# A change to a kernel

A Trainium2 kernel in raw Bass. Each change is traced through the code before it is run; then its result is given, and at the end why.

## The inputs

From the reference program:

~~~python
D_MODEL = 2048
BATCH = 1
SEQ = 256
DEPTH = 1
POOL_WIDTH = 1024
POOL_GROUPS = 4
POOL_WINDOWS = (2, 4, 8, 16)
POOL_GROUP_DIM = POOL_WIDTH // POOL_GROUPS
CONF_WIDTH = 1024
CONF_KERNEL = 31
SCONV_WIDTH = 1024
SCONV_KERNEL = 3
N_BRANCH = 3
OFF_POOL = POOL_WIDTH
OFF_CONF = OFF_POOL + 2 * CONF_WIDTH
OFF_SCONV = OFF_CONF + 3 * SCONV_WIDTH
D_IN = OFF_SCONV + N_BRANCH * D_MODEL
D_FF = 5504
FFN_KERNEL = 3
EPS = 1e-6
DEPTH_2 = 2
GRID_W = 64
CTX_LEN = 256
HD = 64
H_A = 8
D_A = H_A * HD
H_B = 12
HKV_B = 4
D_B = H_B * HD
KV_B = HKV_B * HD
H_C = 6
NOPE_C = 128
ROPE_DIM = 64
QK_C = NOPE_C + ROPE_DIM
V_C = 128
D_C = H_C * V_C
Q_LORA = 768
KV_LORA = 512
D_MIX = D_A + D_B + D_C
N_IN = 3 * D_A + D_B + 2 * KV_B + Q_LORA + KV_LORA + ROPE_DIM + D_MIX
NA_ROWS = 8
NA_COLS = 16
SW_WINDOW = 128
SW_BLOCK = 128
Q_BLOCK = 128
ROPE_BASE = 10000.0
ADA_SCALE = 0.5
NEG_INF = -1e30
_drawn_inputs = setup_inputs
def setup_inputs(seed=0):
    out = dict(first_inputs(seed))
    for name, value in second_inputs(seed + 1).items():
        if name != "x":
            out[name + "_2"] = value
    return out
def setup_inputs(seed=0):
    import zlib
    import numpy as np
    out = dict(_drawn_inputs(seed))
    spreads = {}
    factors = {'gate_b': 8.0,
     'pool_scale': 2.673,
     'conf_conv_b': 4.894,
     'conf_ln_g': 3.374,
     'conf_ln_b': 8.0,
     'ctx_2': 3.242,
     'norm_w_2': 8.0,
     'b_ada_2': 8.0,
     'qn_a_2': 8.0,
     'kn_a_2': 8.0,
     'rpb_a_2': 8.0,
     'qn_b_2': 8.0,
     'kn_b_2': 8.0,
     'sink_b_2': 8.0,
     'qa_norm_2': 8.0,
     'kva_norm_2': 8.0,
     'w_qb_2': 4.386,
     'qn_c_2': 8.0,
     'kn_c_2': 8.0}
    for name, (base, spread) in spreads.items():
        noise = np.random.default_rng([zlib.crc32(name.encode()), seed]).standard_normal(out[name].shape)
        drawn = base * np.exp(spread * noise) if base else spread * noise
        out[name] = __import__('jax').numpy.asarray(drawn.astype(out[name].dtype))
    for name, factor in factors.items():
        out[name] = (out[name] * factor).astype(out[name].dtype)
    return out
~~~

## The kernel

This version passes the check below. Parts that the changes do not touch are left out, as marked.

~~~python
from contextlib import ExitStack
import numpy as np
import concourse.bass as bass
from concourse import mybir
F32 = mybir.dt.float32
F32R = mybir.dt.float32r
ALU = mybir.AluOpType
ACT = mybir.ActivationFunctionType
AX_X = mybir.AxisListType.X
P = 128
D = 2048
S = 256
KD = D // P
# ... lines 14 to 21 left out
AHEAD = 3
# ... lines 23 to 32 left out
FF_GROUPS = FF_CH // FF_GROUP
# ... lines 34 to 49 left out
def weave(quarters, mods, before=0, lags=(0, 1, 2)):
    out, pos, cpos, a, n = [], 0, 0, 0, len(quarters)
    out = [dict(pre=[], mods=[], rows=[], fold=[], add=[]) for _ in range(n)]
    for t, (nq, m) in list(enumerate(zip(quarters, mods), 0)):
        if t == 0 and before:
            for _ in range(before):
                out[0]["pre"].append((pos, a))
                if a % 8 == 7:
                    for lag, what in zip(lags, ("rows", "fold", "add")):
                        out[min(lag, n - 1)][what].append(a // 8)
                pos, a = pos + 1, a + 1
        out[t].update(pos=pos, cpos=cpos, nq=nq)
        pos += nq
        cpos += nq
        for _ in range(m):
            out[t]["mods"].append((pos, a))
            if a % 8 == 7:
                for lag, what in zip(lags, ("rows", "fold", "add")):
                    out[min(t + 1 + lag, n - 1)][what].append(a // 8)
            pos, a = pos + 1, a + 1
    assert a % 8 == 0
    return out
# ... lines 72 to 80 stand in the diff
Z_MODS = [0, Z_BEFORE]
OUT_BLOCK = FF_GROUPS * FFN_BLOCKS
Z_BLOCK = OUT_BLOCK + sum(MOD_OUT) // 8
assert Z_BLOCK + Z_BEFORE // 8 == ADA_BLOCKS
PHASES = [("conf", 32, 16), ("sconv", 48, 24), ("pool", 16, 8), ("mix", 2, 8),
          ("br_c", 48, 32), ("br_a", 48, 32), ("br_b", 48, 32), ("wo", 32, 16),
          ("ffn_rest", 4 * FF_REST + 16, 2 * FF_REST + 16), ("ffn", FFN_Q * FF_GROUPS, 32 * FF_GROUPS)]
for _l in range(LAYERS):
    _n = Z_SPLIT[_l]
    PHASES += [(f"z{_l}", 2 * _n[0] + Z_MODS[_l], _n[0]), (f"a{_l}", 24, 12), (f"za{_l}", 2 * _n[1], _n[1]),
               (f"b{_l}", 20, 10), (f"zb{_l}", 2 * _n[2], _n[2]), (f"c{_l}", 22, 11), (f"kvb{_l}", 12, 12),
               (f"qb{_l}", 9, 9), (f"out{_l}", 32 + (0 if _l else sum(MOD_OUT)), 16)]
Q0, T0 = {}, {}
_q = _t = 0
for _name, _nq, _nt in PHASES:
    Q0[_name], T0[_name] = _q, _t
    _q, _t = _q + _nq, _t + _nt
NQ = _q
def _banks():
    banks, free, last = [], [], {}
    for name, _, nt in PHASES:
        for t in range(nt):
# ... lines 103 to 110 left out
for _l in range(LAYERS):
    CHUNKS.update({Q0[f"kvb{_l}"] + _i: KV_LORA // P for _i in range(12)})
    CHUNKS.update({Q0[f"qb{_l}"] + _i: Q_LORA // P for _i in range(9)})
CHUNKS.update({Q0["ffn_rest"] + 4 * FF_REST + _i: FF_REST for _i in range(16)})
def _converted():
    of = []
    for name, nq, _ in PHASES:
        own = set()
        if name == "ffn":
            own = {FFN_Q * g + pos for g in range(FF_GROUPS) for e in FFN_WEAVE for pos, _ in e["mods"]}
        elif name in ("z0", "z1"):
            l = int(name[1])
            own = {pos for e in Z_WEAVE[l] for pos, _ in e["pre"] + e["mods"]}
        elif name == "out0":
            own = {pos for e in OUT_WEAVE for pos, _ in e["mods"]}
        of += [Q0[name] + k for k in range(nq) if k not in own]
# ... lines 127 to 129 left out
C0 = {name: next(c for c, s in enumerate(SQ) if s >= Q0[name]) for name, _, _ in PHASES}
# ... lines 131 to 154 left out
for _l in range(LAYERS):
    STAGES += [f"{_s}{_l}" for _s in ("gains", "a", "b", "c")] + ["out0"] * (_l == 0)
STAGES.remove("gains1")
STAGES.insert(STAGES.index("out0"), "gains1")
# ... lines 159 to 172 left out
def build(nc, stream, xT, ctxT, params, consts, natten, out):
# ... lines 174 to 195 left out
    X = sb("X", [KD, 2 * S], F32, "x")
# ... lines 197 to 209 left out
    ada_t = sb("ada_t", [2, 96], F32, "small", o); o += 96 * 2 * 4
# ... lines 211 to 247 left out
    with ExitStack() as ctx:
        psum = ctx.enter_context(nc.psum_tensor("psum", [P, 8, 512], F32))
        def sem(name):
            return ctx.enter_context(nc.semaphore(name))
# ... lines 252 to 280 left out
        rows_ready = sem("rows_ready")
# ... lines 282 to 310 left out
        x_tile = sem("x_tile")
        rsq_ready = sem("rsq_ready")
        rsq_used = sem("rsq_used")
# ... lines 314 to 332 left out
        def xjob(name, gname, goff, after, cat):
            srcs = [whole(X[:, k, 0:S]) for k in range(KD)]
            if cat:
                pieces = [(X[:, k, 0:S], [(0, S, pv(gname, goff + k), None)], hcat, k) for k in range(KD)]
                job(name, srcs, D, S, cat=pieces, after=after)
            else:
                job(name, srcs, D, S, scale=[(X[:, k, 0:S], pv(gname, goff + k), 0, P) for k in range(KD)],
# ... lines 340 to 404 left out
        def projections(name, l):
# ... lines 406 to 417 left out
            if name in "ab":
                nt = 12 if name == "a" else 10
                nq_, nv_ = (4, 4) if name == "a" else (6, 2)
                for t in range(nt):
                    tiles_.append((Q0[f"{name}{l}"] + 2 * t, 2, 8, hcat, 0, w if t < nq_ else 2 * S, qkv, t))
# ... lines 423 to 425 left out
            else:
                for t in range(11):
                    tiles_.append((Q0[f"c{l}"] + 2 * t, 2, 8, hcat, 0, 2 * S if t < 5 else w, qkv, t + 6 if t < 5 else t - 5))
                for t in range(12):
                    tiles_.append((Q0[f"kvb{l}"] + t, 1, 4, ckvcat, 0, 2 * S, cqk if t < 6 else qkv, KN + t if t < 6 else t - 6))
                for t in range(9):
                    tiles_.append((Q0[f"qb{l}"] + t, 1, 6, hcat, 10, w, cqk, QROPE + t // 3 if t % 3 == 0 else 2 * (t // 3) + t % 3 - 1))
# ... lines 433 to 495 left out
        def pair_of(l, kind, c, qt):
# ... lines 497 to 502 left out
            if kind == "a":
                u.update(qk=[[(qkv[r, c, q0:q0 + P], qkv[r, 4 + c, k0:k0 + nk]) for r in halves_]], v=[P * c, P * c + HD],
                         nv=HD, y=X[:, c, q0:q0 + P])
# ... lines 506 to 508 left out
            elif kind == "b":
                t = c // 3
                u.update(qk=[[(qkv[r, c, q0:q0 + P], qkv[r, 6 + t, k0:k0 + nk]) for r in halves_]], v=[P * t, P * t + HD],
                         nv=HD, y=X[:, 4 + c, q0:q0 + P], sink=H_B * l + B_ORDER[2 * c])
# ... lines 513 to 515 left out
            else:
                u.update(qk=[[(cqk[:, 2 * c + a, q0:q0 + P], cqk[:, KN + 2 * c + a, k0:k0 + nk]) for a in range(2)],
                             [(cqk[r, QROPE + c, q0:q0 + P], cqk[r, KR + c, k0:k0 + nk]) for r in halves_]],
                         v=[P * (2 * c), P * (2 * c + 1)], nv=P, y=X[:, 10 + 2 * c:12 + 2 * c, q0:q0 + P])
# ... lines 520 to 530 left out
        def beside(kind, l):
            n, slots = len(PAIRS_OF[f"{kind}{l}"]), 4 * Z_SPLIT[l]["ab".index(kind) + 1]
            at = {2 + p * (slots - 3) // (n + 1): p for p in range(n + 2)}
            assert len(at) == n + 2 and max(at) < slots
            z0 = sum(Z_SPLIT[l][:"ab".index(kind) + 1])
# ... lines 536 to 539 left out
        XT = {"wo": 0, "ffn": KD, "out0": 2 * KD, "out1": 3 * KD + 1}
        RS = {"wo": 0, "ctx": KD, "ffn": 2 * KD, "out0": 3 * KD}
        SIG = {"conf": 0, "sconv": 8, "br_c": 16, "br_a": 32, "br_b": 48, "ffn": 64, "z0": 64 + FF_CH, "z1": 64 + FF_CH + KD}
        Z_TILE = [[(name, t) for name, n in zip((f"z{l}", f"za{l}", f"zb{l}"), Z_SPLIT[l]) for t in range(n)]
# ... lines 544 to 546 left out
        def _(sp):
            sp.dma_start(par[:, :], params).then_inc(params_in, 16)
            sp.dma_start(X[:, :, 0:S], xT).then_inc(x_in, 16)
# ... lines 550 to 573 left out
            for a, b in done:
                sp.wait_ge(x_tile, XT["out1"] + b)
                sp.dma_start(out[:, a:b, :], X[:, a:b, 0:S]).then_inc(out_done, 16)
            sp.wait_ge(out_done, 16 * len(done))
        @block.scalar
        def _(act):
            def hi(c, d=0):
                if isinstance(d, int) and c + d >= NC:
                    return
                s = SQ[c]
                slot = s % SLOTS
                act.wait_ge(raw_in[slot], 16 * (s // SLOTS + 1) + 16 // SLOTS * d)
                act.wait_ge(weights_used, (SQ[c - HI_SLOTS] + SLOTS if c >= HI_SLOTS else HI_SLOTS + c) + d + 1)
                n = used(s, d)
                act.activation(whi[:, c % HI_SLOTS, 0:n], raw[:, slot, 0:n], ACT.Copy).then_inc(hi_ready, 1)
            def plain(name, nq, step, peel=0):
                def body(i):
                    for k in range(step):
                        hi(C0[name] + k + AHEAD, step * i)
# ... lines 593 to 631 left out
            def square(no, ring, d, srcs, scales):
                for m, (ap, scale) in enumerate(zip(srcs, scales)):
                    last = act.activation(rsq[:, ring, S * m:S * m + S], ap(), ACT.Square, scale=scale)
                last.then_inc(rsq_ready, 1)
            def pair(j, m):
# ... lines 637 to 640 left out
                for i in range(2):
                    k = 2 * m + i
                    act.activation(hfull[:, n % 2, i, :], scaled[:, n % 2, i, :], ACT.Identity,
                                   scale=gain[:, k, c:c + 1], bias=ada_t[:, c, 48 * l + k:48 * l + k + 1])
                act.drain()
# ... lines 646 to 648 left out
            for n in range(AHEAD):
                hi(n)
            act.wait_ge(x_in, 16)
            run_job(JOBS_OF["norm1"][0])
            def conf(i):
                for k in range(8):
                    s, d = Q0["conf"] + k, 8 * i
                    hi(C0["conf"] + k + AHEAD, d)
# ... lines 657 to 659 left out
            def sconv(i):
                for k in range(24):
                    s, d = Q0["sconv"] + k, 24 * i
                    hi(C0["sconv"] + k + AHEAD, d)
# ... lines 664 to 669 left out
            for k in range(16):
                hi(C0["pool"] + k + AHEAD)
                if k % 2 == 1:
                    piece(PIECE["pooled"] + k // 2, 0, thirdcat, k // 2, 0)
            for k in range(2):
                hi(C0["mix"] + k + AHEAD)
                for m in range(4):
                    piece(PIECE["mixed"] + 4 * k + m, 0, hcat, KB + 4 * k + m, S)
            def branch(name, r):
                def body(i):
                    for k in range(24):
                        s, d = Q0[name] + k, 24 * i
                        hi(C0[name] + k + AHEAD, d)
# ... lines 683 to 701 left out
            def y_hi(l, g):
# ... lines 703 to 706 left out
                act.activation(hcat[:, a:b, 0:chunks_w(l)], X[:, a:b, 0:chunks_w(l)], ACT.Copy).then_inc(ycat_hi, 1)
# ... lines 708 to 712 left out
            def wo(i):
                for k in range(8):
                    hi(C0["wo"] + k + AHEAD, 8 * i)
                    if k % 2 == 1:
                        t, d = k // 2, 4 * i
                        act.wait_ge(x_tile, XT["wo"] + t + d + 1)
                        act.wait_ge(rsq_used, RS["wo"] + t + d + 1)
                        act.activation(pick(hcat, 4 * i + t, 0, S), pick(X, 4 * i + t, 0, S), ACT.Identity,
                                       scale=pv("norm2_g", 4 * i + t)).then_inc(norm2_hi, 1)
                        square(RS["wo"] + t, t % 2, d, [lambda: pick(X, 4 * i + t, 0, S)], [1.0])
            repeat(act, 4, wo)
            def ffn(weave_, c0, cb, n, g=0, at_=None):
                for t, e in enumerate(weave_):
                    hi(c0 + e["cpos"] + AHEAD, FFN_Q * g)
# ... lines 727 to 734 left out
                    if e["nq"] == 2:
                        hi(c0 + e["cpos"] + 1 + AHEAD, FFN_Q * g)
                    if at_:
                        at_(t)
            def rest_extra(t):
                if t == 0:
                    root(JOBS_OF["norm2"][0])
                if t >= 2 * FF_REST:
                    k = t - 2 * FF_REST
                    act.wait_ge(ctx_in, 16)
                    act.wait_ge(rsq_used, RS["ctx"] + k + 1)
                    square(RS["ctx"] + k, k % 2, 0, [lambda: X[:, k, S:2 * S]], [1.0])
# ... lines 747 to 752 left out
            def finished(k):
                act.wait_ge(x_tile, XT["ffn"] + k + 1)
                act.wait_ge(rsq_used, RS["ffn"] + k + 1)
                square(RS["ffn"] + k, k % 2, 0, [lambda: X[:, k, 0:S]] * 2, [fin_gain[:, k:k + 1], 1.0])
            def last_extra(t):
                if t == 0:
                    act.wait_ge(vector_stage, STAGE["silu_c"])
                    act.activation(fin_gain[:, :], fin_gain[:, :], ACT.Sqrt)
                    act.drain()
# ... lines 762 to 769 left out
            def projected(name, l):
                tiles_, items = projections(name, l)
                first = T0[f"{name}{l}"]
                for u, (s, nq) in enumerate(t[0:2] for t in tiles_):
                    hi(SQ.index(s) + AHEAD)
                    for_heads(items[u], first, l)
                    if nq == 2:
                        hi(SQ.index(s) + 1 + AHEAD)
# ... lines 778 to 832 left out
                of_tile(ACT.Sigmoid, tmp, BANK[T0[name] + t], SQ[C0[name] + 2 * t + 1], 0, SIG[f"z{l}"] + z, 0,
                        width=chunks_w(l))
            def z_beside(kind, l, carry):
                name, us = f"z{kind}{l}", PAIRS_OF[f"{kind}{l}"]
                at = beside(kind, l)
                z0 = sum(Z_SPLIT[l][:"ab".index(kind) + 1])
                n = Z_SPLIT[l]["ab".index(kind) + 1]
                for s in range(4 * n):
                    p = at[s] if s in at else len(us) + 1
                    if s % 4 == 0 and s:
                        gate(l, z0 + s // 4 - 1)
                    if s % 2 == 0:
                        hi(C0[name] + s // 2 + AHEAD)
                    if s < len(carry):
                        for_heads(carry[s], T0[f"{kind}{l}"], l)
                    if p < len(us):
                        probabilities(us[p])
                    if 1 <= p <= len(us):
                        transposed(us[p - 1])
                gate(l, z0 + n - 1)
            for l in range(LAYERS):
# ... lines 854 to 868 stand in the diff
                        hi(C0[f"z{l}"] + e["cpos"] + AHEAD)
                    hi(C0[f"z{l}"] + e["cpos"] + 1 + AHEAD)
                    gate(l, t)
                    if l:
                        pair(JOBS_OF["hc1"][0], 2 * t)
                        pair(JOBS_OF["hc1"][0], 2 * t + 1)
                for kind in "ab":
                    z_beside(kind, l, projected(kind, l))
                carry = projected("c", l)
                us = PAIRS_OF[f"c{l}"]
                n = len(us)
                for p in range(n + 3):
                    if p < len(carry):
                        for_heads(carry[p], T0[f"c{l}"], l)
                    if 2 <= p < n + 2:
                        transposed(us[p - 2])
                    if p < n:
                        probabilities(us[p])
                    for g in {n: (0,), n + 1: (1, 2, 3), n + 2: (4, 5)}.get(p, ()):
                        y_hi(l, g)
                if l:
# ... lines 890 to 898 stand in the diff
                        square(RS["out0"] + t, t % 2, 0, [lambda: X[:, t, 0:S], lambda: X[:, t, S:2 * S]], [1.0, 1.0])
                    else:
                        square(RS["out0"] + t, t % 2, 0, [lambda: X[:, t, 0:S]], [1.0])
        @block.vector
        def _(vec):
            def fence():
                vec.drain()
            def stage(name):
                vec.drain().then_inc(vector_stage, 1)
            def lo(c, d=0, dc=None):
                if isinstance(d, int) and c + d >= NC:
                    return
                s = SQ[c]
                slot = s % SLOTS
                vec.wait_ge(hi_ready, c + (d if dc is None else dc) + 1)
                n = used(s, d)
                vec.tensor_tensor(wlo[:, slot, 0:n], raw[:, slot, 0:n], whi[:, c % HI_SLOTS, 0:n].bitcast(F32),
                                  ALU.subtract).then_inc(lo_ready, 1)
            def tile_done(s, d):
                vec.wait_ge(weights_used, s + d + SLOTS + 1)
            def axpy(dst, src, scalar):
                return vec.scalar_tensor_tensor(dst, src, scalar, dst, ALU.mult, ALU.add)
            def cat_lo_part(J, m):
# ... lines 922 to 924 left out
                for a, b, _, shift in parts:
# ... lines 926 to 928 left out
                    else:
                        last = vec.scalar_tensor_tensor(dst, tmp[:, n % 2, a:b], shift, h, ALU.add, ALU.subtract)
                last.then_inc(cat_lo, 1)
            def deviation(j):
# ... lines 933 to 935 left out
                vec.tensor_scalar(r, sum_of(j), 1.0 / J["n"], J["eps"], ALU.mult,
                                  ALU.add).then_inc(stat_ready, 1)
# ... lines 938 to 945 left out
            def cat_chunk(j, m):
                J = jobs[j]
                if m < len(J["cat"]):
# ... lines 949 to 955 left out
                    vec.drain().then_inc(cat_tmp, 1)
# ... lines 957 to 963 left out
            def pair(j, m):
                _, c = jobs[j]["pairs"]
                n = jobs[j]["pair0"] + m
                if m < KD // 2:
                    vec.wait_ge(h_hi, n + 1)
                    vec.tensor_tensor(scaled[:, n % 2, :, :], X[:, 2 * m:2 * m + 2, S * c:S * c + S],
                                      rst_of(j).unsqueeze(1).to_broadcast([P, 2, S]), ALU.mult)
                    vec.drain().then_inc(scaled_ready, 1)
# ... lines 972 to 976 left out
            def gains(l):
                for c in range(2):
                    vec.scalar_tensor_tensor(gain[:, :, c], ada_t[:, c, 48 * l + KD:48 * l + 2 * KD], 1.0,
                                             pv("norm_w", KD * l, KD), ALU.add, ALU.mult)
# ... lines 981 to 984 left out
                stage(f"gains{l}")
# ... lines 986 to 990 left out
            for n in range(AHEAD):
                lo(n)
            vec.wait_ge(x_in, 16)
            run_job(JOBS_OF["norm1"][0])
            def conf(i):
                for k in range(8):
                    s, d = Q0["conf"] + k, 8 * i
                    lo(C0["conf"] + k + AHEAD, d)
                    if k % 4 == 3:
# ... lines 1000 to 1003 left out
                        vec.drain().then_inc(sig_used, 1)
            repeat(vec, 4, conf)
            def taps(c, first, n):
                for t in range(first, min(first + n, CONF_K)):
                    wt = pv("conf_w", c * CONF_K + (CONF_K - 1 - t))
                    if t == 0:
                        vec.tensor_scalar(pick(conv, c, 0, S), pick(glu, c, 0, S), wt, pv("conf_b", c),
                                          ALU.mult, ALU.add)
# ... lines 1012 to 1014 left out
            def sconv(i):
                for k in range(24):
                    s, d = Q0["sconv"] + k, 24 * i
                    lo(C0["sconv"] + k + AHEAD, d)
                    c = k // 6
                    bank = (T0["sconv"] + k // 2) % BANKS
                    if k % 6 == 3:
                        no = SIG["sconv"] + c
                        tile_done(s, d)
# ... lines 1024 to 1026 left out
                        vec.drain().then_inc(sig_used, 1)
# ... lines 1028 to 1033 left out
                    if k % 6 == 5:
                        n = PIECE["sconv"] + c
                        tile_done(s, d)
# ... lines 1037 to 1039 left out
                        vec.drain().then_inc(piece_ready, 1)
            repeat(vec, 2, sconv)
            vec.memset(upad[:, :, 0:PADW], 0.0)
            for k in range(16):
                s = Q0["pool"] + k
                lo(C0["pool"] + k + AHEAD)
                if k % 2 == 1:
                    t = k // 2
                    n = PIECE["pooled"] + t
                    tile_done(s, 0)
                    vec.tensor_copy(upad[:, 0, PADW:], psum[:, (T0["pool"] + t) % BANKS, 0:S]).then_inc(psum_free, 1)
                    shift, m = 1, 0
                    while shift < POOL_WINDOWS[t // 2]:
                        fence()
                        vec.tensor_tensor(upad[:, m + 1, PADW:], upad[:, m, PADW:], upad[:, m, PADW - shift:PADW + S - shift],
                                          ALU.add)
# ... lines 1056 to 1063 left out
                    vec.drain().then_inc(piece_ready, 1)
            for k in range(2):
                s = Q0["mix"] + k
                lo(C0["mix"] + k + AHEAD)
                tile_done(s, 0)
                for m in range(4):
# ... lines 1070 to 1074 left out
                    vec.drain().then_inc(piece_ready, 1)
            def branch(name):
                def body(i):
                    for k in range(24):
                        s, d = Q0[name] + k, 24 * i
                        lo(C0[name] + k + AHEAD, d)
                        if k % 3 == 2:
                            t = k // 3
                            no = SIG[name] + t
                            acc = pick(X, 8 * i + t, S, 2 * S)
                            tile_done(s, d)
# ... lines 1086 to 1089 left out
                            vec.drain().then_inc(sig_used, 1)
                            if name == "br_c":
                                taps(POOL_CONV + i, 4 * t, 4)
                            elif name == "br_a":
                                vec.tensor_tensor(acc, acc, dst, ALU.add)
                            else:
                                n = PIECE["acc"] + t
                                vec.wait_ge(piece_lo, n + 8 * i + 1)
                                vec.tensor_tensor(tmp[:, n % 2, 0:S], acc, dst, ALU.add).then_inc(piece_ready, 1)
                repeat(vec, 2, body)
            branch("br_c")
            vec.drain().then_inc(conv_ready, 1)
# ... lines 1102 to 1108 left out
            stage("centered")
# ... lines 1110 to 1115 left out
            for k in range(KB):
                vec.wait_ge(ln_act, k + 1)
                vec.scalar_tensor_tensor(conv[:, k, :], conv[:, k, :], pv("ln_b", k), glu[:, k, :], ALU.add,
# ... lines 1119 to 1123 left out
            stage("third_cat")
            branch("br_b")
            def y_lo(l, g):
# ... lines 1127 to 1129 left out
                vec.tensor_tensor(hcat[:, a:b, 2 * S:2 * S + w], X[:, a:b, 0:w], hcat[:, a:b, 0:w].bitcast(F32),
                                  ALU.subtract).then_inc(ycat_lo, 1)
            def mean_squares(l, g):
# ... lines 1133 to 1148 left out
                vec.tensor_tensor(st, own, other, ALU.add).then_inc(col_used, 1)
                fence()
                vec.tensor_scalar(st, st, 1.0 / QK_C, EPS, ALU.mult, ALU.add).then_inc(mean_sq_ready, 1)
# ... lines 1152 to 1168 left out
            stage("acc_cat")
            def add_up(bank, j):
                xj = pick(X, j, 0, S)
                vec.tensor_tensor(xj, psum[:, bank, 0:S], xj, ALU.add).then_inc(psum_free, 1)
            def add_to_x(bank, j):
                add_up(bank, j)
                vec.drain().then_inc(x_tile, 1)
# ... lines 1176 to 1182 left out
            vec.tensor_scalar(fin_gain[:, :], fin_gain[:, :], EPS, None, ALU.add)
            stage("silu_c")
            def wo(i):
                for k in range(8):
                    s, d = Q0["wo"] + k, 8 * i
                    if k % 2 == 0:
                        lo(C0["wo"] + k + AHEAD, d)
                        continue
                    j = 4 * i + k // 2
                    tile_done(s, d)
                    add_to_x((T0["wo"] + k // 2) % BANKS, j)
                    lo(C0["wo"] + k + AHEAD, d)
                    vec.wait_ge(norm2_hi, 4 * i + (k // 2 + 1))
                    vec.scalar_tensor_tensor(pick(hcat, j, 2 * S, 3 * S), pick(X, j, 0, S), pv("norm2_g", j),
# ... lines 1197 to 1199 left out
            def mod_rows(e, last, d):
                for b in e["rows"]:
                    tile_done(last, d)
                    vec.tensor_copy(arow[:, b % 2, :], psum[:, 4 + b % 2, :])
                    vec.drain().then_inc(rows_ready, 1)
            def mod_add(e, block0):
                for b in e["add"]:
                    vec.wait_ge(fold_ready, block0 + b + 1)
                    for c in range(2):
                        j = 4 * block0 + 4 * b
                        dst = ada_t[:, c, j:j + 4] if isinstance(j, int) else ada_t[:, c, bass.ds(j, 4)]
                        vec.tensor_tensor(dst, psum[:, 6, 8 * (b % 2):8 * (b % 2) + 8].rearrange("p (j c) -> p j c", c=2)[:, :, c],
                                          pv("b_ada", j, 4), ALU.add)
            def ffn(weave_, c0, q0, t0, cb, block0, n, g=0, at_=None):
                d = FFN_Q * g
                for t, e in enumerate(weave_):
                    for k in range(e["nq"]):
                        lo(c0 + e["cpos"] + k + AHEAD, d, FFN_C * g)
                    if at_:
                        at_(t)
                    s = q0 + e["pos"] + e["nq"] - 1
                    tile_done(s, d)
                    if t < 2 * n:
# ... lines 1223 to 1233 left out
                        if v == 0:
                            vec.drain().then_inc(gate_ready, 1)
                        else:
# ... lines 1237 to 1241 left out
                            vec.drain().then_inc(sig_used, 1)
# ... lines 1243 to 1249 left out
                    mod_add(e, FFN_BLOCKS * g + block0)
# ... lines 1251 to 1264 left out
            ffn(REST_WEAVE, C0["ffn_rest"], Q0["ffn_rest"], T0["ffn_rest"], 0, 0, FF_REST, at_=rest_extra)
            repeat(vec, FF_LOOP, lambda g: ffn(FFN_WEAVE, C0["ffn"], Q0["ffn"], T0["ffn"], FF_REST, 0, FF_GROUP, g))
            for g in range(FF_LOOP, FF_GROUPS):
                ffn(FFN_WEAVE, C0["ffn"] + FFN_C * g, Q0["ffn"] + FFN_Q * g, T0["ffn"] + 32 * g,
                    FF_REST + FF_GROUP * g, FFN_BLOCKS * g, FF_GROUP, at_=ctx_extra if g == FF_LOOP else last_extra)
            stage("x_ffn")
            def projected(name, l):
                tiles_, items = projections(name, l)
                for u, (s, nq) in enumerate(t[0:2] for t in tiles_):
                    lo(SQ.index(s) + AHEAD)
                    for_heads(items[u], l)
                    if nq == 2:
                        lo(SQ.index(s) + 1 + AHEAD)
                    w, dst, j = tiles_[u][5:8]
                    tile_done(s + nq - 1, 0)
                    ps = psum[:, BANK[T0[f"{name}{l}"] + u], 0:w]
                    if name == "c" and u >= 23 and (u - 23) % 3 == 0:
                        vec.wait_ge(csq_ready, CSQS * l + 7 + u - 23 + 1)
                        vec.tensor_scalar(dst[:, j, 0:w], ps, pv("qn_cr", l), None, ALU.mult).then_inc(psum_free, 1)
                        vec.drain().then_inc(rope_in, 1)
# ... lines 1285 to 1287 left out
            def for_heads(todo, l):
                for it in todo:
                    if it[0] == "fin":
                        deviation(it[1])
                        if jobs[it[1]]["roped"]:
                            vec.drain().then_inc(rope_in, 1)
                    elif it[0] == "kpe":
                        vec.tensor_tensor(qk_weight, pv("kn_cn", l), pv("qn_cn", l), ALU.mult)
                        vec.tensor_scalar(cqk[:, KR, :], qkv[:, 10, :], pv("kn_cr", l), None, ALU.mult)
                        vec.drain().then_inc(rope_in, 1)
                    elif it[0] == "rope":
# ... lines 1299 to 1304 left out
                        vec.tensor_tensor(ropes[r], ropes[r], t, ALU.add)
# ... lines 1306 to 1316 left out
            def maxima(no):
# ... lines 1318 to 1322 left out
                if u["bias"] is not None:
                    n = u["bias"]
                    vec.wait_ge(bias_in[n % BIASES], 16 * (n // BIASES + 1))
                    vec.scalar_tensor_tensor(ps[:, :, 0:S], bias[:, n % BIASES, :, :], 1.0 / u["scale"], ps[:, :, 0:S],
                                             ALU.mult, ALU.add)
                    fence()
                elif u["swa"] is not None:
                    a = P * (1 - u["swa"])
                    mask = cv("swa", P * u["swa"], P * u["swa"] + P).unsqueeze(1).to_broadcast([P, 2, P])
                    vec.tensor_tensor(ps[:, :, a:a + P], ps[:, :, a:a + P], mask, ALU.add)
# ... lines 1333 to 1343 left out
            def norms(no):
# ... lines 1345 to 1348 left out
                if u["sink"] is not None:
                    vec.tensor_tensor(total, total, stat[:, 16 + b:18 + b], ALU.add)
# ... lines 1351 to 1364 left out
            def z_done(l, z):
# ... lines 1366 to 1368 left out
                vec.tensor_tensor(X[:, z, 0:w], psum[:, BANK[T0[name] + t], 0:w], tmp[:, no % 2, 0:w],
                                  ALU.mult).then_inc(psum_free, 1)
                vec.drain().then_inc(sig_used, 1)
            def z_beside(kind, l, carry):
                name, us = f"z{kind}{l}", PAIRS_OF[f"{kind}{l}"]
                at = beside(kind, l)
                z0 = sum(Z_SPLIT[l][:"ab".index(kind) + 1])
                n = Z_SPLIT[l]["ab".index(kind) + 1]
                for s in range(4 * n):
                    p = at[s] if s in at else None
                    if s % 4 == 2 and s > 2:
                        z_done(l, z0 + s // 4 - 1)
                    if p is not None and p < len(us):
                        maxima(us[p])
                    if s % 2 == 0:
                        lo(C0[name] + s // 2 + AHEAD)
                    if s < len(carry):
                        for_heads(carry[s], l)
                    if s == 1:
                        stage(f"{kind}{l}")
                    if p is not None and p >= 2:
                        gated(us[p - 2])
                    if p is not None and p < len(us):
                        norms(us[p])
                z_done(l, z0 + n - 1)
            def gate_col(c, j):
                return ada_t[:, c, j:j + 1] if isinstance(j, int) else ada_t[:, c, bass.ds(j, 1)]
            for l in range(LAYERS):
                w = chunks_w(l)
# ... lines 1398 to 1413 stand in the diff
                    s = Q0[f"z{l}"] + e["pos"]
                    if t:
                        lo(C0[f"z{l}"] + e["cpos"] + AHEAD)
                    lo(C0[f"z{l}"] + e["cpos"] + 1 + AHEAD)
                    if l:
                        pair(JOBS_OF["hc1"][0], 2 * t)
                        pair(JOBS_OF["hc1"][0], 2 * t + 1)
                    z_done(l, t)
                    mod_rows(e, s + 1, 0)
                    mod_add(e, Z_BLOCK)
                if l:
                    pair(JOBS_OF["hc1"][0], KD // 2)
                fence()
                for kind in "ab":
                    z_beside(kind, l, projected(kind, l))
                carry = projected("c", l)
                stage(f"c{l}")
                us = PAIRS_OF[f"c{l}"]
                n = len(us)
                for p in range(n + 3):
                    if p < n:
# ... lines 1435 to 1443 left out
                def out_tile(l, j, bank, s, d):
                    if isinstance(j, int) and j % 8 == 0:
                        vec.wait_ge(resid_in[j // 8], 48 if l else 32)
                    if l == 0:
                        xj = X[:, j, 0:S]
                        vec.scalar_tensor_tensor(xj, xj, pv("final_g", j), fin_rst[:, :], ALU.mult, ALU.mult)
                        fence()
                    split = l == 0 and j == KD - 1
                    if split:
                        vec.wait_ge(half_done, 1)
                    else:
                        tile_done(s, d)
                    for c in range(1 if split else w // S):
                        xj = pick(X, j, S * c, S * c + S)
                        last = vec.scalar_tensor_tensor(xj, psum[:, bank, S * c:S * c + S],
                                                        gate_col(c, 48 * l + 2 * KD + j), xj, ALU.mult, ALU.add)
                    last.then_inc(psum_free, 1)
                def out_tiles(i):
                    for k in range(8):
                        lo(C0["out1"] + k + AHEAD, 8 * i)
                        if k % 2 == 1:
                            out_tile(1, 4 * i + k // 2, BANK[T0["out1"] + k // 2], Q0["out1"] + k, 8 * i)
                            vec.drain().then_inc(x_tile, 1)
                if l:
                    out_tiles(0)
                    out_tiles(1)
                    out_tiles(2)
                    out_tiles(3)
# ... lines 1472 to 1480 stand in the diff
                        mod_rows(e, s, 0)
                        mod_add(e, OUT_BLOCK)
        @block.tensor
        def _(pe):
            def weight(c, col, n=P):
                return whi[:, c % HI_SLOTS, col:col + n], wlo[:, SQ[c] % SLOTS, col:col + n]
            def tile(s, d, ts, td, cat, c0, loff, width, nq=2, nch=8, k0=0, ready=None, beside_=None):
                pe.wait_ge(psum_free, FREE[ts] + td)
                dst = psum[:, BANK[ts], 0:width]
                for q in range(nq):
                    pe.wait_ge(lo_ready, s + q + d + 1)
                    if ready:
                        ready(q)
                    for k in range(nch):
                        kk = k0 + 8 * q + k
                        h, l_ = weight(s + q, P * k)
                        pe.matmul(dst, h, cat[:, kk, c0:c0 + width], start=(q == 0 and k == 0), stop=False)
                        pe.matmul(dst, h, cat[:, kk, c0 + loff:c0 + loff + width], start=False, stop=False)
                        last = pe.matmul(dst, l_, cat[:, kk, c0:c0 + width], start=False,
                                         stop=(q == nq - 1 and k == nch - 1))
                        if k == nch - 1:
                            last.then_inc(weights_used, 1)
                        if beside_ and k % 4 == 3:
                            beside_(2 * q + k // 4)
            def tiles(name, count, step, cat, c0, loff, width, skip=0):
                def body(i, t0=0):
# ... lines 1507 to 1514 left out
            def mod_quarters(mods, q0, d):
                for m, (pos, a) in enumerate(mods):
                    s, q = q0 + pos, a % 8
                    if m % 2 == 0:
                        for s_ in (q0 + pos_ for pos_, _ in mods[m:m + 2]):
                            pe.wait_ge(raw_in[s_ % SLOTS], 16 * (s_ // SLOTS + 1) + 16 // SLOTS * d)
                    for k in range(2):
                        j = 2 * q + k
                        g = j % 4
                        last = pe.matmul(psum[32 * g:32 * g + 32, 4 + a // 8 % 2, :], cs[:, j, :],
                                         raw[:, s % SLOTS, 512 * k:512 * k + 512], start=(j < 4), stop=(j >= 12))
                    last.then_inc(weights_used, 1)
# ... lines 1527 to 1648 left out
            def ffn(weave_, c0, q0, t0, cb, block0, n, g=0, at_=None, first=None):
# ... lines 1650 to 1652 left out
                for t, e in enumerate(weave_):
# ... lines 1654 to 1662 left out
                    mod_quarters(e["mods"], q0, FFN_Q * g)
# ... lines 1664 to 1666 left out
            ffn(REST_WEAVE, C0["ffn_rest"], Q0["ffn_rest"], T0["ffn_rest"], 0, 0, FF_REST, at_=JOBS_OF["norm2"][0],
                first=lambda q: pe.wait_ge(norm2_lo, 8 * q + 8))
            with pe.Fori(0, FF_LOOP) as g_:
                ffn(FFN_WEAVE, C0["ffn"], Q0["ffn"], T0["ffn"], FF_REST, 0, FF_GROUP, g_)
            for g_ in range(FF_LOOP, FF_GROUPS):
                ffn(FFN_WEAVE, C0["ffn"] + FFN_C * g_, Q0["ffn"] + FFN_Q * g_, T0["ffn"] + 32 * g_,
# ... lines 1673 to 1775 left out
            def z_beside(kind, l, carry):
# ... lines 1777 to 1786 left out
                for t in range(Z_SPLIT[l]["ab".index(kind) + 1]):
                    tile(C0[name] + 2 * t, 0, T0[name] + t, 0, hcat, 0, 2 * S, chunks_w(l),
                         beside_=lambda h: slot(4 * t + h))
            def last_out0(c, quarters=(0, 1)):
                s, bank = C0["out0"] + OUT_WEAVE[-1]["cpos"], 5 if c else BANK[T0["out0"] + KD - 1]
                if not c:
                    pe.wait_ge(psum_free, FREE[T0["out0"] + KD - 1])
# ... lines 1794 to 1796 left out
                        kk = 8 * q + k
                        h, l_ = weight(s + q, P * k)
                        dst, x0 = psum[:, bank, 0:S], S * c
                        pe.matmul(dst, h, hcat[:, kk, x0:x0 + S], start=(kk == 0), stop=False)
                        pe.matmul(dst, h, hcat[:, kk, 2 * S + x0:3 * S + x0], start=False, stop=False)
                        last = pe.matmul(dst, l_, hcat[:, kk, x0:x0 + S], start=False, stop=(kk == KD - 1))
                    if c:
                        last.then_inc(weights_used, 1)
                return last
            for l in range(LAYERS):
                w = chunks_w(l)
                e = Z_WEAVE[l][0]
                if l == 0:
                    pe.wait_ge(h_lo, jobs[JOBS_OF["hc0"][0]]["pair0"] + KD // 2 + 2)
                    pe.wait_ge(psum_free, T0["z0"] + 2)
                    ctx_part(0, 0)
                    run_job(JOBS_OF["hx0"][0])
                    ctx_part(0, 1)
                    ctx_part(1, 0)
                    ctx_part(1, 1)
                    run_job(JOBS_OF["final"][0])
                else:
# ... lines 1819 to 1825 stand in the diff
                    if t >= 2:
                        tile(C0[f"z{l}"] + e["cpos"], 0, T0[f"z{l}"] + t, 0, hcat, 0, 2 * S, w)
                    mod_fold(e, Z_BLOCK)
                for kind in "ab":
                    z_beside(kind, l, projected(kind, l))
                carry = projected("c", l)
                pe.wait_ge(vector_stage, STAGE[f"c{l}"])
                us = PAIRS_OF[f"c{l}"]
                for p in range(len(us) + 3):
                    if p < len(us):
                        scores(us[p])
                    if p < len(carry):
                        for_heads(carry[p], T0[f"c{l}"], l)
                    if p == 2:
                        pe.wait_ge(col_used, 6 * l + 6)
                        pe.wait_ge(vt_used, VTS_OF[f"c{l}"][-1] + 1)
                    if 2 <= p <= len(us) + 1:
                        transposes(us[p - 2])
                    if p >= 3:
                        values(us[p - 3])
                def y_ready(q):
                    pe.wait_ge(ycat_lo, len(YCAT) * l + (2, len(YCAT))[q])
# ... lines 1848 to 1851 left out
                for t, e in enumerate(OUT_WEAVE):
                    if 0 < t < KD - 1:
                        tile(C0["out0"] + e["cpos"], 0, T0["out0"] + t, 0, hcat, 0, 2 * S, w)
                    elif t:
                        last_out0(0).then_inc(half_done, 1)
                    mod_fold(e, OUT_BLOCK)
                    mod_quarters(e["mods"], Q0["out0"], 0)
        @block.gpsimd
        def _(pool):
# ... lines 1861 to 1865 left out
            def taps(c, first, n):
                for t in range(first, min(first + n, CONF_K)):
                    wt = pv("conf_w", c * CONF_K + (CONF_K - 1 - t))
                    if t == 0:
                        pool.tensor_scalar(pick(conv, c, 0, S), pick(glu, c, 0, S), wt, pv("conf_b", c), ALU.mult,
                                           ALU.add)
                    else:
                        pool.tensor_scalar(tap[:, t % 2, 0:S - t], pick(glu, c, 0, S - t), wt, None, ALU.mult)
                        pool.drain()
                        pool.tensor_tensor(pick(conv, c, t, S), pick(conv, c, t, S), tap[:, t % 2, 0:S - t], ALU.add)
                pool.drain()
# ... lines 1877 to 1886 left out
            pool.drain().then_inc(conv_pool, 1)
# ... lines 1888 to 1890 left out
            pool.dma_start(X[:, :, S:2 * S], ctxT).then_inc(ctx_in, 16)
            def add_square(no, ring, d, acc):
                pool.wait_ge(rsq_ready, no + d + 1)
                pool.tensor_tensor(acc, acc, rsq[:, ring, 0:acc.shape[-1]], ALU.add)
                pool.drain().then_inc(rsq_used, 1)
            def wo(i):
                for t in range(4):
                    add_square(RS["wo"] + t, t % 2, 4 * i, racc[:, 0, 0:S])
            pool.sem_inc(rsq_used, 2)
            pool.memset(racc[:, :, :], 0.0)
            pool.drain()
            repeat(pool, 4, wo)
            pool.drain().then_inc(sq_ready, 1)
            for c in range(FF_REST):
                piece(PIECE["ffn"] + c, 0, thirdcat, c, 0, S)
            for k in range(KD):
                add_square(RS["ctx"] + k, k % 2, 0, racc[:, 0, S:2 * S])
            pool.drain().then_inc(sq_ready, 1)
# ... lines 1909 to 1912 left out
            for k in range(KD):
                add_square(RS["ffn"] + k, k % 2, 0, racc[:, 1, :])
            pool.drain().then_inc(sq_ready, 2)
# ... lines 1916 to 1924 left out
            for l in range(LAYERS):
                r = resid.rearrange("p (k t) -> p k t", k=KD)[:, :, 0:S]
                pool.wait_ge(vector_stage, STAGE["out0" if l else "x_ffn"])
                pool.dma_start(r, X[:, :, 0:S]).then_inc(spilled, 16)
                pool.wait_ge(vt_used, VTS_OF[f"a{l}"][-1] + 1)
                biases_in(f"a{l}")
                for a, b, done in ((0, 8, 2), (8, KD, len(YCAT))):
                    pool.wait_ge(ycat_lo, len(YCAT) * l + done)
                    pool.dma_start(X[:, a:b, 0:S], r[:, a:b, :]).then_inc(resid_in[a // 8], 16)
                    if l == 0:
                        pool.dma_start(X[:, a:b, S:2 * S], ctxT[:, a:b, :]).then_inc(resid_in[a // 8], 16)
                if l == 0:
                    pool.memset(racc[:, 0, :], 0.0)
                    pool.drain()
                    for k in range(KD - 1):
                        add_square(RS["out0"] + k, k % 2, 0, racc[:, 0, :])
                    for k in (KD - 1, KD):
                        add_square(RS["out0"] + k, k % 2, 0, racc[:, 0, S * (k - KD + 1):S * (k - KD + 2)])
                        pool.drain().then_inc(sq_ready, 1)
# ... lines 1944 to 1949 left out
def _stream(w):
# ... lines 1951 to 1963 left out
    def put_woven(weave_, tiles_, mod0):
        for e, t in zip(weave_, tiles_):
            for _, a_ in e["pre"]:
# ... lines 1967 to 1976 left out
    for l in range(LAYERS):
# ... lines 1978 to 1981 left out
        na, nb = Z_SPLIT[l][0], sum(Z_SPLIT[l][:2])
        put_woven(Z_WEAVE[l], zq[:na], 8 * Z_BLOCK)
# ... lines 1984 to 1997 left out
        else:
            put_woven(OUT_WEAVE, oq, 8 * OUT_BLOCK)
# ... lines 2000 to 2080 left out
~~~

## The check

Each version is built for the chip and then run in the instruction-level simulator with its race detector on. The run must end, and the outputs must be finite and agree with the reference within bounds. A version can fail by a data race, a semaphore race, a deadlock, NaN or inf, wrong values, a read of memory that it has not written, or a refusal by the build. The simulator fills memory that was never written with NaN and refuses most reads of bytes that still belong to an earlier tile. The race detector takes semaphore waits and drains, with what follows from them, as order. Queue order serves between TensorE's matmuls and transposes, except in the row-tile case below; on another engine it does not order a compute instruction's write after an earlier compute instruction's read, whatever the distance. It also counts as data races, when nothing orders them, two engines on one PSUM bank and 32-partition quadrant, reads included; two matmuls from different row tiles of one tiling mode into one bank and quadrant; and two Pool instructions in which different Q7 cores both read or both write the same 16 partitions, the cores being counted from each operand's start partition. A wait on an engine's compute instruction covers its earlier compute instructions. Most reads of SBUF or PSUM bytes last written under another tensor's name are refused, padding included.

## Change 1, to the kernel above

~~~diff
--- before.py
+++ after.py
@@ -72,9 +72,9 @@
 FFN_WEAVE = weave([2] * 2 * FF_GROUP + [1] * KD, MOD_FFN, lags=(0, 2, 3))
 REST_WEAVE = weave([2] * 2 * FF_REST + [1] * KD, [0] * (2 * FF_REST + KD))
 Z_SPLIT = [(2, 6, 8), (4, 5, 7)]
-Z_BEFORE = 8
-MOD_OUT = [0] + [2] * 12 + [0] * 3
-Z_WEAVE = [weave([2] * Z_SPLIT[0][0], [0] * KD), weave([2] * Z_SPLIT[1][0], [0] * KD, Z_BEFORE, (1, 3, 3))]
+Z_BEFORE = 0
+MOD_OUT = [0] + [4] * 4 + [2] * 8 + [0] * 3
+Z_WEAVE = [weave([2] * Z_SPLIT[0][0], [0] * KD), weave([2] * Z_SPLIT[1][0], [0] * KD, Z_BEFORE)]
 OUT_WEAVE = weave([2] * KD, MOD_OUT)
 FFN_BLOCKS = sum(MOD_FFN) // 8
 FFN_Q = 3 * KD + sum(MOD_FFN)
@@ -854,15 +854,16 @@
                 w = chunks_w(l)
                 if l == 0:
                     hi(C0["z0"] + AHEAD)
+                if l:
+                    hi(C0["z1"] + 2)
                 root(JOBS_OF[f"hx{l}"][0])
-                if l:
-                    act.wait_ge(x_tile, XT["out0"] + KD + 1)
-                    act.wait_ge(rsq_used, RS["out0"] + KD + 1)
-                    square(RS["out0"] + KD, KD % 2, 0, [lambda: X[:, KD - 1, S:2 * S]], [1.0])
                 for m in range(KD // 2):
-                    if l and m <= AHEAD:
-                        hi(C0["z1"] + m)
                     pair(JOBS_OF[f"hx{l}"][0], m)
+                    if l and m == 0:
+                        act.wait_ge(x_tile, XT["out0"] + KD + 1)
+                        act.wait_ge(rsq_used, RS["out0"] + KD + 1)
+                        square(RS["out0"] + KD, KD % 2, 0, [lambda: X[:, KD - 1, S:2 * S]], [1.0])
+                        hi(C0["z1"] + 3)
                 root(JOBS_OF["hc1" if l else "final"][0])
                 for t, e in enumerate(Z_WEAVE[l]):
                     if t:
@@ -890,9 +891,8 @@
                     plain(f"out{l}", 32, 8, peel=1)
                     continue
                 for t, e in enumerate(OUT_WEAVE):
-                    for k in range(2):
-                        if 2 * t + k + AHEAD < 32:
-                            hi(C0["out0"] + 2 * t + k + AHEAD)
+                    for k in range(2 if t < KD - 1 else 1):
+                        hi(C0["out0"] + 2 * t + k + AHEAD)
                     act.wait_ge(x_tile, XT["out0"] + t + 1)
                     act.wait_ge(rsq_used, RS["out0"] + t + 1)
                     if t < KD - 1:
@@ -1398,16 +1398,17 @@
                 if l == 0:
                     lo(C0["z0"] + AHEAD)
                 deviation(JOBS_OF[f"hx{l}"][0])
-                if l:
-                    tile_done(Q0["out0"] + OUT_WEAVE[-1]["pos"] + 1, 0)
-                    xj = X[:, KD - 1, S:2 * S]
-                    vec.scalar_tensor_tensor(xj, psum[:, 5, 0:S], ada_t[:, 1, 3 * KD - 1:3 * KD], xj, ALU.mult, ALU.add)
-                    vec.drain().then_inc(x_tile, 1)
-                    stage("out0")
                 for m in range(KD // 2 + 1):
                     pair(JOBS_OF[f"hx{l}"][0], m)
-                    if l and m <= AHEAD:
-                        lo(C0["z1"] + m)
+                    if l and m == 0:
+                        tile_done(Q0["out0"] + OUT_WEAVE[-1]["pos"] + 1, 0)
+                        xj = X[:, KD - 1, S:2 * S]
+                        vec.scalar_tensor_tensor(xj, psum[:, 5, 0:S], ada_t[:, 1, 3 * KD - 1:3 * KD], xj, ALU.mult, ALU.add)
+                        vec.drain().then_inc(x_tile, 1)
+                        lo(C0["z1"] + 2)
+                        stage("out0")
+                    if l and m == 1:
+                        lo(C0["z1"] + 3)
                 deviation(JOBS_OF["hc1" if l else "final"][0])
                 vec.wait_ge(spilled, 16 * (l + 1))
                 for t, e in enumerate(Z_WEAVE[l]):
@@ -1472,9 +1473,8 @@
                 else:
                     gains(1)
                     for t, e in enumerate(OUT_WEAVE):
-                        for k in range(2):
-                            if 2 * t + k + AHEAD < 32:
-                                lo(C0["out0"] + 2 * t + k + AHEAD)
+                        for k in range(2 if t < KD - 1 else 1):
+                            lo(C0["out0"] + 2 * t + k + AHEAD)
                         s = Q0["out0"] + e["pos"] + 1
                         out_tile(0, t, BANK[T0["out0"] + t], s, 0)
                         vec.drain().then_inc(x_tile, 1)
@@ -1819,7 +1819,6 @@
                     last_out0(1, (0,))
                     run_job(JOBS_OF["hx1"][0])
                     last_out0(1, (1,))
-                    mod_quarters(e["pre"], Q0["z1"], 0)
                     run_job(JOBS_OF["hc1"][0])
                 first_two(f"z{l}", lambda kk: pair_ready(JOBS_OF[f"hx{l}"][0], kk))
                 for t, e in enumerate(Z_WEAVE[l]):
~~~

### Trace

1. Hunks in order.
   - Hunk 1: `Z_BEFORE` goes 8 to 0. `MOD_OUT` goes to `[0] + [4]*4 + [2]*8 + [0]*3`. Z1's weave gets default lags (0, 1, 2). This alters `OUT_WEAVE`, the stream order, `Q0`, PSUM banks 4 and 5 (rows) and 6 (folds), `arow`, `ada_t`, and `rows_ready`/`fold_ready`.
   - Hunk 2 (scalar, start of z1): `hi(C0["z1"]+2)` before `root`. The `square` of chunk KD-1 and `hi(+3)` move after pair 0.
   - Hunk 3 (scalar, out0): the `< 32` guard goes; t = 15 issues one `hi`.
   - Hunk 4 (vector, start of z1): the bank 5 tail of out0, its `x_tile`, and `stage("out0")` move after pair 0, with `lo(+2)`; `lo(+3)` comes after pair 1.
   - Hunk 5 (vector, out0): same as hunk 3, for `lo`.
   - Hunk 6 (tensor): the `mod_quarters(e["pre"], ...)` call goes.

2. Do the counts agree? `MOD_OUT` has 1+4+8+3 = 16 entries and sums to 32. It summed to 24 before, with 8 more in z1. `Z_BLOCK + Z_BEFORE // 8` was OUT_BLOCK+3+1 and is now OUT_BLOCK+4+0, so the assert holds. `a % 8 == 0` holds at 32 and at 0.

3. Who converts the z1 weights? At t = 14 the out0 loop issues chunks 31 and 32. At t = 15 it issues 33. The out0 mods are excluded in `_converted`, so out0 has 32 chunks and 32, 33 are z1+0 and z1+1. Then +2 and +3 follow on both engines. Each chunk is issued once, in order, which suits the cumulative `hi_ready` and `lo_ready` counts.

4. Can the z1 start deadlock? PE runs `last_out0(1, (0,))`, then hx1, then `last_out0(1, (1,))`.
   - `hi(z1+2)` needs at most old weights, presumably those of chunk 30 (`HI_SLOTS` is left out). PE releases chunk 30 before hx1 without the scalar engine's root.
   - Vector does deviation and pair 0, then waits by `tile_done` for the second quarter, which depends on no later vector work. It then posts `x_tile`.
   - Scalar, after pair 0, squares and issues `hi(+3)`. Vector's `lo(+3)` comes after pair 1.
   - No cycle shows in the printed lines.

5. Does pair 0 overwrite `hcat` data that `last_out0(1)` still reads? Pair 0 touches chunks 0 and 1. Quarter 0 reads kk 0..7 and precedes hx1 on the tensor queue, and hx1's sum is what `deviation` and `root` need. Quarter 1 reads kk 8..15, which later pairs write only after vector's `tile_done` following pair 0. The tail update touches `X[:, KD-1, S:2*S]`, while pair 0 scales columns 0:S of chunks 0 and 1. These places stay disjoint or ordered.

6. Bank 5 for the last half: block 3 now lands in bank `4 + 3 % 2` = 5. Its rows are copied out at t = 13, and PE must fold them at t = 14 before `last_out0(1)`. A fold has to follow its row copy, since it consumes `arow`, so the reuse is ordered.

7. Now run `weave` for out0 with lags (0, 1, 2), which place rows at t+1, fold at t+2 and add at t+3 after a block's last mod.
   - t = 1: a 0..3; t = 2: a 4..7. Block 0: rows 3, fold 4, add 5.
   - t = 3: a 8..11; t = 4: a 12..15. Block 1: rows 5, fold 6, add 7.
   - t = 5..8: a 16..23. Block 2: rows 9, fold 10, add 11.
   - t = 9..12: a 24..31. Block 3: rows 13, fold 14, add 15.
   
   Before the change, blocks ended at t = 4, 8 and 12, so rows came at 5, 9, 13 and adds at 7, 11, 15. Each add then preceded the next block's rows by two tiles. Now block 0's add and block 1's rows share t = 5.

8. Are block 0's read of bank 6 and block 1's fold into bank 6 ordered? The vector loop at t = 5 ends with `mod_rows(e, s, 0)` and then `mod_add(e, OUT_BLOCK)`. So `vec.drain().then_inc(rows_ready, 1)` for block 1 comes before the `tensor_tensor` that reads `psum[:, 6, 0:8]` for block 0. `mod_add` increments nothing. A wait on `rows_ready` covers only vector's earlier instructions, so it leaves that read out.

9. What else could hold PE back before the fold at t = 6? PE's order there is `tile(...)`, then `mod_fold(e, OUT_BLOCK)`.
   - Tile 6 waits `lo_ready` for chunks 12 and 13. Vector issues chunk 13 as 2*5+0+3, at the head of t = 5, ahead of the add.
   - `psum_free` for tile 6 can at most ask for out_tile 5, also ahead of the add. Out_tile 6 cannot be asked for, since it follows tile 6.
   - The mods' `raw_in` waits concern slots reused from earlier positions.
   
   After the add, vector's next increments belong to t = 6: first `lo` of chunks 15 and 16, then out_tile 6. PE at tile 6 needs neither. The body of `mod_fold` is left out. Its necessary wait is for rows and, as step 8 found, the add has no semaphore of its own to wait for.

10. Do different columns help? Block 0 uses columns 0:8 and block 1 columns 8:16 of bank 6. The Trainium skill's PSUM page says a TensorE write and a VectorE read collide on the same bank and 32-partition quadrant, even at disjoint columns. The add reads all 128 partitions, so the fold's quadrants are shared. The check counts that pair as a data race.

11. The other folds: block 1's add at t = 7 precedes block 2's rows at t = 9, so fold 10 is ordered. Block 2's add at 11 precedes rows at 13, so fold 14 is ordered. Block 3's add at 15 has no later fold in z1. `arow[:, b % 2]` for block 2 at t = 9 follows `fold_ready` of block 0, seen at t = 5. Row banks: block 2 starts bank 4 at t = 5, after fold 0 at t = 4. Only the 0-to-1 pair is exposed.

12. Weighing: conversions, hand-over to z1, bank 5 and counts close. The dense `[4]*4` start puts `rows_ready` for block 1 ahead of block 0's bank 6 read, leaving the t = 6 fold unordered against it on every schedule. The forecast is a data race on PSUM bank 6 between TensorE's fold and VectorE's add. Only an unusual extra wait in the unseen `mod_fold` would prevent it.

Verdict before the run: it fails with a data race (chance of passing: 12 in 100).

### Result

The version failed with a data race.

~~~text
PsumBankConflict: PSUM bank conflict (core 0): PE WRITE(psum) and the earlier DVE READ(psum) both use PSUM bank 6, partitions 0-31, and nothing orders them: the earlier instruction is DVE instruction #2270 and engine PE is only synchronized with DVE instructions through #2268.
Prior Instruction I-10715 : DVE TensorTensor out=[dt.float32@ada_t_65_set+176:[[192, 128], [1, 4]]] in=[dt.float32@psum_set+3073:[[4096, 128], [2, 4]], dt.float32@par_62_set+770:[[878, 128], [1, 4]]] op=AluOpType.add 
Current Instruction I-25609 :  PE Matmult wait:S[rows_ready]>=22 out=[dt.float32@psum_set+3080:[[4096, 128], [1, 2]]] in=[dt.float32@con_63_set+1280:[[1282, 128], [1, 2]], dt.float32@arow_86_set+512:[[1024, 128], [1, 128]]] start_tensor_calc=True stop_tensor_calc=True tile_size=(128, 128) tile_position=(0, 0) 
~~~

## Trying a fix

Steps 8 to 10 found it. PE's `rows_ready>=22` is block 1's fold at `psum_set+3080`. DVE instruction #2270 is block 0's add, reading `+3073`; synchronization reaches only #2268. A repair can put that add before the `rows_ready` drain; swapping the two calls does so.

~~~diff
--- before.py
+++ after.py
@@ -1479,6 +1479,6 @@
                         out_tile(0, t, BANK[T0["out0"] + t], s, 0)
                         vec.drain().then_inc(x_tile, 1)
+                        mod_add(e, OUT_BLOCK)
                         mod_rows(e, s, 0)
-                        mod_add(e, OUT_BLOCK)
         @block.tensor
         def _(pe):
~~~

At t = 5 block 0's add now precedes block 1's copy, so the drain that raises `rows_ready` covers both reads of bank 6. The add's `fold_ready` wait asks for the fold at t = 4, which precedes tile 5 on the tensor queue, so no cycle arises. No count changes, and the other adds share no tile with a row copy. The remaining risk is a fault at the rewritten z1 start, which this stop hid. Chance of passing: 86 in 100.

The patched version passed the check.

The run confirms that adding before copying orders the fold after both adds, and the rewritten z1 start passed too; the patched version was not run on a chip. This cures the fault: the increment now covers the reads. Its cost is that block 1's signal waits for block 0's adds, which is the order the fold needs. The z loop has the old call order, but with `Z_BEFORE = 0` it handles no block.

## Why change 1 failed

The rule is from the Trainium skill's PSUM page: a TensorE write and a VectorE read collide on one bank and quadrant, even at disjoint columns. Before the change the adds of out0's blocks 0 and 1 came two tiles before the next block's rows (7 against 9, 11 against 13), so the drain after those rows covered them. A chip is exposed: it does not arbitrate, and colliding reads mostly return wrong data. Whether the accesses would overlap there was not run.

The trace in hindsight. The forecast was right, and steps 7 to 10 decided it. Step 9 rested on the left-out body of `mod_fold`; the message settles it, since no wait there or earlier had synchronized PE with the add. Step 4 rested on the left-out `HI_SLOTS`; the patched version keeps those hunks and passed, so no deadlock arises there in the simulator.

To carry over. When producer steps are packed more densely, recheck which consumer read now shares an iteration with a later block's signal: a semaphore posted before a PSUM read does not cover that read, even if the next write takes other columns of the bank.
